# PE transposes queued and issued one at a time between the matmuls of later blocks, with the MLP's operand-combination times moved

A Trainium2 kernel in Tile, reviewed for correctness before it was run.

## The reference

~~~python
import math
import jax, jax.numpy as jnp
from jax import lax
import numpy as np
D_MODEL = 2048
BATCH = 1
SEQ = 256
DEPTH = 2
N_MIXERS = 2
N_MLA_LAYERS = (DEPTH + 1) // 2
N_SSM_LAYERS = DEPTH // 2
D_FF = 4 * D_MODEL
RMS_EPS = 1e-6
MLA_HEADS = 16
QK_NOPE_DIM = 128
QK_ROPE_DIM = 64
QK_HEAD_DIM = QK_NOPE_DIM + QK_ROPE_DIM
V_HEAD_DIM = 128
Q_LORA_RANK = 512
KV_LORA_RANK = 512
MLA_IN_DIM = Q_LORA_RANK + KV_LORA_RANK + QK_ROPE_DIM
ROPE_THETA = 10000.0
Q_BLOCK = 128
SSM_EXPAND = 2
SSM_D_INNER = SSM_EXPAND * D_MODEL
SSM_HEAD_DIM = 64
SSM_HEADS = SSM_D_INNER // SSM_HEAD_DIM
SSM_GROUPS = 8
SSM_HEADS_PER_GROUP = SSM_HEADS // SSM_GROUPS
SSM_STATE = 128
SSM_CONV_WIDTH = 4
SSM_CHUNK = 256
SSM_CONV_DIM = SSM_D_INNER + 2 * SSM_GROUPS * SSM_STATE
SSM_IN_DIM = SSM_D_INNER + SSM_CONV_DIM + SSM_HEADS
kernel_name = "hybrid_mla_mamba2_sqrelu_trunk"
def rms_norm(x, g):
    xf = x.astype(jnp.float32)
    y = xf * lax.rsqrt(jnp.mean(xf * xf, axis=-1, keepdims=True) + RMS_EPS)
    return (y * g.astype(jnp.float32)).astype(x.dtype)
def rope_tables(positions):
    inv_freq = ROPE_THETA ** (-jnp.arange(0, QK_ROPE_DIM, 2, dtype=jnp.float32) / QK_ROPE_DIM)
    ang = positions.astype(jnp.float32)[..., None] * inv_freq
    return jnp.cos(ang), jnp.sin(ang)
def apply_rope(x, cos, sin):
    x1, x2 = jnp.split(x, 2, axis=-1)
    c = cos[:, :, None, :].astype(x.dtype)
    s = sin[:, :, None, :].astype(x.dtype)
    return jnp.concatenate([x1 * c - x2 * s, x2 * c + x1 * s], axis=-1)
def causal_block_attention(q, k, v):
    B, S, H, Dq = q.shape
    n_blk = S // Q_BLOCK
    scale = Dq ** -0.5
    q_blocks = q.reshape(B, n_blk, Q_BLOCK, H, Dq).transpose(1, 0, 2, 3, 4)
    k_pos = jnp.arange(S)
    def one_block(args):
        blk_idx, q_blk = args
        s = jnp.einsum('bqhd,bkhd->bhqk', q_blk, k, preferred_element_type=jnp.float32) * scale
        q_pos = blk_idx * Q_BLOCK + jnp.arange(Q_BLOCK)
        mask = k_pos[None, :] <= q_pos[:, None]
        p = jax.nn.softmax(jnp.where(mask, s, -jnp.inf), axis=-1).astype(v.dtype)
        return jnp.einsum('bhqk,bkhd->bqhd', p, v)
    o = lax.map(one_block, (jnp.arange(n_blk), q_blocks))
    return o.transpose(1, 0, 2, 3, 4).reshape(B, S, H, v.shape[-1])
def mla_mixer(h, cos, sin, w_in, q_norm_g, w_uq, kv_norm_g, w_ukv, qn_g, kn_g, w_o):
    B, S, _ = h.shape
    a = h @ w_in
    c_q, c_kv, k_rope = jnp.split(a, [Q_LORA_RANK, Q_LORA_RANK + KV_LORA_RANK], axis=-1)
    q = (rms_norm(c_q, q_norm_g) @ w_uq).reshape(B, S, MLA_HEADS, QK_HEAD_DIM)
    kv = (rms_norm(c_kv, kv_norm_g) @ w_ukv).reshape(B, S, MLA_HEADS, QK_NOPE_DIM + V_HEAD_DIM)
    k_nope, v = jnp.split(kv, [QK_NOPE_DIM], axis=-1)
    k_rope = jnp.broadcast_to(k_rope[:, :, None, :], (B, S, MLA_HEADS, QK_ROPE_DIM))
    k = jnp.concatenate([k_nope, k_rope], axis=-1)
    q = rms_norm(q, qn_g)
    k = rms_norm(k, kn_g)
    q = jnp.concatenate([q[..., :QK_NOPE_DIM], apply_rope(q[..., QK_NOPE_DIM:], cos, sin)], axis=-1)
    k = jnp.concatenate([k[..., :QK_NOPE_DIM], apply_rope(k[..., QK_NOPE_DIM:], cos, sin)], axis=-1)
    o = causal_block_attention(q, k, v)
    return o.reshape(B, S, MLA_HEADS * V_HEAD_DIM) @ w_o
def causal_depthwise_conv(x, w, b):
    C = x.shape[-1]
    out = lax.conv_general_dilated(
        x, w[:, None, :], window_strides=(1,), padding=[(SSM_CONV_WIDTH - 1, 0)],
        dimension_numbers=('NWC', 'WIO', 'NWC'), feature_group_count=C)
    return out + b
def ssd_chunked_scan(x, dt, a, b, c):
    B, S, G, HG, P = x.shape
    N = b.shape[-1]
    L = math.gcd(S, SSM_CHUNK)
    nc = S // L
    xdt = x.astype(jnp.float32) * dt[..., None]
    log_a = dt * a
    def to_chunks(t):
        return t.reshape((B, nc, L) + t.shape[2:]).swapaxes(0, 1)
    xs = (to_chunks(xdt), to_chunks(log_a),
          to_chunks(b.astype(jnp.float32)), to_chunks(c.astype(jnp.float32)))
    tril = jnp.tril(jnp.ones((L, L), dtype=bool))
    def chunk_step(state, inp):
        x_c, la_c, b_c, c_c = inp
        cum = jnp.cumsum(la_c, axis=1)
        diff = cum[:, :, None] - cum[:, None, :]
        decay = jnp.exp(jnp.where(tril[None, :, :, None, None], diff, -jnp.inf))
        cb = jnp.einsum('blgn,bsgn->blsg', c_c, b_c)
        y_diag = jnp.einsum('blsgh,bsghp->blghp', cb[..., None] * decay, x_c)
        y_off = jnp.einsum('blgn,bghpn->blghp', c_c, state) * jnp.exp(cum)[..., None]
        decay_to_end = jnp.exp(cum[:, -1:] - cum)
        new_state = state * jnp.exp(cum[:, -1])[..., None, None] + jnp.einsum(
            'blgn,blghp->bghpn', b_c, x_c * decay_to_end[..., None])
        return new_state, y_diag + y_off
    state0 = jnp.zeros((B, G, HG, P, N), jnp.float32)
    _, ys = lax.scan(chunk_step, state0, xs)
    return ys.swapaxes(0, 1).reshape(B, S, G, HG, P)
def ssm_mixer(h, w_in, conv_w, conv_b, dt_bias, a_log, d_skip, norm_g, w_out):
    B, S, _ = h.shape
    zxbcdt = h @ w_in
    z, xbc, dt = jnp.split(zxbcdt, [SSM_D_INNER, SSM_D_INNER + SSM_CONV_DIM], axis=-1)
    xbc = jax.nn.silu(causal_depthwise_conv(xbc, conv_w, conv_b))
    xs, b_in, c_in = jnp.split(xbc, [SSM_D_INNER, SSM_D_INNER + SSM_GROUPS * SSM_STATE], axis=-1)
    xs = xs.reshape(B, S, SSM_GROUPS, SSM_HEADS_PER_GROUP, SSM_HEAD_DIM)
    b_in = b_in.reshape(B, S, SSM_GROUPS, SSM_STATE)
    c_in = c_in.reshape(B, S, SSM_GROUPS, SSM_STATE)
    dt = jax.nn.softplus(dt.astype(jnp.float32) + dt_bias.astype(jnp.float32))
    dt = dt.reshape(B, S, SSM_GROUPS, SSM_HEADS_PER_GROUP)
    a = -jnp.exp(a_log.astype(jnp.float32)).reshape(SSM_GROUPS, SSM_HEADS_PER_GROUP)
    y = ssd_chunked_scan(xs, dt, a, b_in, c_in)
    y = y + d_skip.astype(jnp.float32).reshape(SSM_GROUPS, SSM_HEADS_PER_GROUP)[..., None] * xs.astype(jnp.float32)
    y = y.reshape(B, S, SSM_D_INNER) * jax.nn.silu(z.astype(jnp.float32))
    y = y.reshape(B, S, SSM_GROUPS, SSM_D_INNER // SSM_GROUPS)
    y = y * lax.rsqrt(jnp.mean(y * y, axis=-1, keepdims=True) + RMS_EPS)
    y = (y.reshape(B, S, SSM_D_INNER) * norm_g.astype(jnp.float32)).astype(h.dtype)
    return y @ w_out
def squared_relu_mlp(h, w_in, w_out):
    u = jax.nn.relu(h @ w_in)
    return (u * u) @ w_out
def setup_inputs(seed: int = 0) -> dict:
    key = jax.random.key(seed)
    ks = jax.random.split(key, 24)
    f32 = jnp.float32
    res_scale = (2 * DEPTH) ** -0.5
    def w(k, shape, fan_in, scale=1.0):
        return jax.random.normal(k, shape, f32) * (scale * fan_in ** -0.5)
    def gain(k, shape):
        return 1.0 + 0.02 * jax.random.normal(k, shape, f32)
    NA, NB = N_MLA_LAYERS, N_SSM_LAYERS
    x = jax.random.normal(ks[0], (BATCH, SEQ, D_MODEL), f32)
    offset = jax.random.randint(ks[1], (BATCH, 1), 0, 4096, dtype=jnp.int32)
    positions = offset + jnp.arange(SEQ, dtype=jnp.int32)[None, :]
    dt0 = jnp.exp(jax.random.uniform(ks[17], (NB, SSM_HEADS), f32,
                                     minval=math.log(1e-3), maxval=math.log(1e-1)))
    return {
        "x": x,
        "positions": positions,
        "mix_norm_g": gain(ks[2], (DEPTH, D_MODEL)),
        "mlp_norm_g": gain(ks[3], (DEPTH, D_MODEL)),
        "mlp_w_in": w(ks[4], (DEPTH, D_MODEL, D_FF), D_MODEL),
        "mlp_w_out": w(ks[5], (DEPTH, D_FF, D_MODEL), D_FF, res_scale),
        "mla_w_in": w(ks[6], (NA, D_MODEL, MLA_IN_DIM), D_MODEL),
        "mla_q_norm_g": gain(ks[7], (NA, Q_LORA_RANK)),
        "mla_w_uq": w(ks[8], (NA, Q_LORA_RANK, MLA_HEADS * QK_HEAD_DIM), Q_LORA_RANK),
        "mla_kv_norm_g": gain(ks[9], (NA, KV_LORA_RANK)),
        "mla_w_ukv": w(ks[10], (NA, KV_LORA_RANK, MLA_HEADS * (QK_NOPE_DIM + V_HEAD_DIM)), KV_LORA_RANK),
        "mla_qk_norm_q": gain(ks[11], (NA, QK_HEAD_DIM)),
        "mla_qk_norm_k": gain(ks[12], (NA, QK_HEAD_DIM)),
        "mla_w_o": w(ks[13], (NA, MLA_HEADS * V_HEAD_DIM, D_MODEL), MLA_HEADS * V_HEAD_DIM, res_scale),
        "ssm_w_in": w(ks[14], (NB, D_MODEL, SSM_IN_DIM), D_MODEL),
        "ssm_conv_w": w(ks[15], (NB, SSM_CONV_WIDTH, SSM_CONV_DIM), SSM_CONV_WIDTH),
        "ssm_conv_b": 0.02 * jax.random.normal(ks[16], (NB, SSM_CONV_DIM), f32),
        "ssm_dt_bias": dt0 + jnp.log(-jnp.expm1(-dt0)),
        "ssm_a_log": jnp.log(jax.random.uniform(ks[18], (NB, SSM_HEADS), f32, minval=1.0, maxval=16.0)),
        "ssm_d": gain(ks[19], (NB, SSM_HEADS)),
        "ssm_norm_g": gain(ks[20], (NB, SSM_D_INNER)),
        "ssm_w_out": w(ks[21], (NB, SSM_D_INNER, D_MODEL), SSM_D_INNER, res_scale),
    }
def reference(x, positions, mix_norm_g, mlp_norm_g, mlp_w_in, mlp_w_out,
              mla_w_in, mla_q_norm_g, mla_w_uq, mla_kv_norm_g, mla_w_ukv,
              mla_qk_norm_q, mla_qk_norm_k, mla_w_o,
              ssm_w_in, ssm_conv_w, ssm_conv_b, ssm_dt_bias, ssm_a_log, ssm_d,
              ssm_norm_g, ssm_w_out):
    cos, sin = rope_tables(positions)
    for i in range(DEPTH):
        h = rms_norm(x, mix_norm_g[i])
        j = i // N_MIXERS
        if i % N_MIXERS == 0:
            mix = mla_mixer(h, cos, sin, mla_w_in[j], mla_q_norm_g[j], mla_w_uq[j],
                            mla_kv_norm_g[j], mla_w_ukv[j], mla_qk_norm_q[j],
                            mla_qk_norm_k[j], mla_w_o[j])
        else:
            mix = ssm_mixer(h, ssm_w_in[j], ssm_conv_w[j], ssm_conv_b[j], ssm_dt_bias[j],
                            ssm_a_log[j], ssm_d[j], ssm_norm_g[j], ssm_w_out[j])
        x = x + mix
        h = rms_norm(x, mlp_norm_g[i])
        x = x + squared_relu_mlp(h, mlp_w_in[i], mlp_w_out[i])
    return x
_drawn_inputs = setup_inputs
def setup_inputs(seed=0):
    import zlib
    import numpy as np
    out = dict(_drawn_inputs(seed))
    spreads = {}
    factors = {'mix_norm_g': 4.522,
     'mlp_norm_g': 3.376,
     'mla_q_norm_g': 8.0,
     'mla_kv_norm_g': 8.0,
     'mla_qk_norm_q': 8.0,
     'mla_qk_norm_k': 8.0,
     'ssm_conv_b': 27.01,
     'ssm_d': 64.0,
     'ssm_norm_g': 47.015}
    for name, (base, spread) in spreads.items():
        noise = np.random.default_rng([zlib.crc32(name.encode()), seed]).standard_normal(out[name].shape)
        drawn = base * np.exp(spread * noise) if base else spread * noise
        out[name] = __import__('jax').numpy.asarray(drawn.astype(out[name].dtype))
    for name, factor in factors.items():
        out[name] = (out[name] * factor).astype(out[name].dtype)
    return out
~~~

## The kernel before

This version passed the check below.

Parts that the change does not touch are left out, as marked.

~~~python
import math
from contextlib import ExitStack, nullcontext
import numpy as np
import concourse.bacc as bacc
import concourse.bass as bass
import concourse.tile as tile
from concourse import bass_utils, mybir
F32 = mybir.dt.float32
F32R = mybir.dt.float32r
I32 = mybir.dt.int32
AF = mybir.ActivationFunctionType
ALU = mybir.AluOpType
AX = mybir.AxisListType
PSUM = bass.MemoryType.PSUM
P = 128
S = 256
D = 2048
FF = 8192
EPS = 1e-6
HEADS = 16
UNITS = 8
HD = 192
GROUPS = 8
SCALE = HD ** -0.5
NEG = -1.0e30
MAGIC = 12582912.0
C_G0, C_GQ, C_GK, C_MQ, C_TRI, C_SEL = 0, 16, 208, 400, 528, 656
C_INV, C_DTB, C_ALOG, C_CW, C_CB, C_END = 720, 752, 816, 880, 1072, 1120
def inv_two_pi_parts():
# ... lines 30 to 32 left out
    for _ in range(5):
        e = math.floor(math.log2(float(rest)))
        step = Fraction(2) ** (e - 11)
        part = (rest / step).__floor__() * step
        parts.append(float(part))
        rest -= part
    return parts
# ... lines 40 to 45 left out
class Flow:
# ... lines 47 to 51 left out
    def fetch(self, ld, cuts=None, beside=None):
        n = ld.src.shape[-1]
        ld.tile = self.pools[ld.pool].tile([P, 1024], F32, tag=ld.pool, name=f"w{ld.pool}{self.loaded}")
# ... lines 55 to 58 left out
    def load(self, upto, cuts=None, beside=None):
        while self.loaded < min(upto, len(self.units)):
            for ld in self.units[self.loaded].loads:
                self.fetch(ld, cuts, beside)
            self.loaded += 1
    def halves(self, raw, n, step=None):
        nc = self.nc
        h = self.pools["wh"].tile([P, 1024], F32R, tag="wh", name=f"wh{self.done}")
        lo = self.pools["wl"].tile([P, 1024], F32R, tag="wl", name=f"wl{self.done}")
        for o in range(0, n, step or n):
            v = slice(o, o + (step or n))
            self.last = nc.scalar.activation(h[:, v], raw[:, v], AF.Copy)
            self.last_lo = nc.vector.tensor_tensor(lo[:, v], raw[:, v], h[:, v].bitcast(F32), ALU.subtract)
        return h, lo
    def narrow_halves(self, raw):
        nc = self.nc
        out = []
        for q, p in enumerate(("wh", "wl")):
            t = self.pools[p].tile([P, 1024], F32R, tag=p, name=f"{p}{self.done}")
# ... lines 78 to 80 left out
            nc.vector.tensor_tensor(v[:, :, 1], w, v[:, :, 0].bitcast(F32), ALU.subtract)
            out.append(t)
        return out
    def convert(self, upto):
        while self.done < min(upto, len(self.units)):
            self.load(self.done + 1)
            self.split[self.done] = self.units[self.done].make()
            self.done += 1
    def next(self, key):
# ... lines 90 to 93 left out
        self.at += 1
        return u, self.split.pop(j)
    def more(self, key):
        return self.at < len(self.units) and self.units[self.at].key == key
    def piece(self, key):
        while True:
            u, (h, lo) = self.next(key)
            n = u.nk * u.n
            end = not self.more(key)
            yield (u.nk, h[:, :n].rearrange("p (k n) -> p k n", k=u.nk),
                   lo[:, :n].rearrange("p (k n) -> p k n", k=u.nk), end)
            if end:
                return
def classical(key, src, nk=4, n=512):
    def units(flow):
# ... lines 109 to 112 left out
        for k in range(0, nk, 2):
            ld = Load("raw", src[:, k * n:(k + 2) * n])
            first = key == ("ain", "q", 0)
            out.append(Unit(key, 2, n, [ld], lambda ld=ld, f=first: flow.halves(ld.tile, 2 * n, 512 if f else None)))
        return out
    return units
# ... lines 119 to 123 left out
def seven(layer, p, src):
# ... lines 125 to 127 left out
    def unit(flow, name, d):
# ... lines 129 to 132 left out
        def make():
            if name == "N7":
# ... lines 135 to 138 left out
                return out
            if name == "N5" and d not in LATE5:
                add("b12", "b11", "b12")
                return halves("b12")
# ... lines 143 to 152 left out
                 "N7": lambda: [load("b12", B12, (0, 1)), load("b22", "raw", (1, 1))],
                 "M2": lambda: [load("M2", "raw", (1, 0))], "N3": lambda: [load("N3", "raw", (1, 1))]}
        return Unit(("s", layer, p, name, d), 2, 512, loads.get(name, list)(), make)
    return unit
class Trunk:
    def __init__(self, tc, ctx, d, out):
        self.tc, self.nc, self.d, self.out = tc, tc.nc, d, out
        nc = self.nc
        pool = lambda name, bufs, **kw: ctx.enter_context(tc.tile_pool(name=name, bufs=bufs, **kw))
        self.c = pool("const", 1)
        self.st = pool("stat", 24)
        self.res = pool("res", 1)
        self.xtp = pool("xt", 8)
        self.k4 = pool("k4", 8)
        self.s2 = pool("s2", 7)
        self.gb = pool("gb", 2)
        self.wp = {"raw": pool("raw", 6), "wh": pool("wh", 4), "wl": pool("wl", 4)}
        self.acc = pool("acc", 4, space=PSUM)
        self.sm = pool("sm", 2, space=PSUM)
        self.yp = pool("yp", 2, space=PSUM)
        self.queue, self.pump = [], None
        self.nsm = 0
        self.uid = 0
    def name(self, s):
        self.uid += 1
        return f"{s}_{self.uid}"
    def later(self, n, fn):
        self.queue.append([n, fn])
    def tick(self):
        ready = []
        for e in self.queue:
            e[0] -= 1
        ready = [e for e in self.queue if e[0] < 0]
        self.queue = [e for e in self.queue if e[0] >= 0]
        for e in ready:
            e[1]()
        if self.pump:
            self.pump()
    def drain(self):
        while self.queue:
            self.tick()
    def stat(self, n):
        return self.st.tile([P, 16], F32, tag="st", name=self.name("st"))[:, :n]
    def scratch(self):
        return self.s2.tile([P, 512], F32, tag="s2", name=self.name("s2"))
    def acc_tile(self):
        return self.acc.tile([P, 512], F32, tag="acc", name=self.name("acc"))
    def bank(self, wide=True):
        if wide == "acc":
            return self.acc_tile()
        self.nsm += 1
        if wide and self.nsm % 2:
            return self.yp.tile([P, 512], F32, tag="yp", name=self.name("yp"))
        return self.sm.tile([P, 512], F32, tag="sm", name=self.name("sm"))
    def ktile(self, pool, dt=F32R):
        return pool.tile([P, 4, 256], dt, tag=pool.name, name=self.name(pool.name))
    def rsqrt(self, ssq, n, width, eps=EPS, scale=None):
        nc = self.nc
        v, r = self.stat(n), self.stat(n)
        nc.vector.tensor_scalar(v, ssq, 1.0 / width, eps, ALU.mult, ALU.add)
        self.pow = nc.gpsimd.tensor_tensor(r, v, self.mhalf[:, :n], ALU.pow)
        return r
    def root(self, mean, more, n):
        v, r = self.stat(n), self.stat(n)
        self.nc.gpsimd.tensor_tensor(v, mean, more, ALU.add)
        self.pow = self.nc.gpsimd.tensor_tensor(r, v, self.mhalf[:, :n], ALU.pow)
        return r
    def square_sum(self, src, acc, scale=1.0):
        n = src.shape[-1]
        junk = self.scratch()
        self.nc.scalar.activation(junk[:, :n], src, AF.Square, scale=scale, accum_out=acc)
    def split_out(self, h, lo, src):
        self.nc.scalar.activation(h, src, AF.Copy)
        self.nc.vector.tensor_tensor(lo, src, h.bitcast(F32), ALU.subtract)
    def words(self, src, n, pool=None):
        if pool:
            q = pool.tile([P, n * P], F32R, tag="tr", name=self.name("tr"), bufs=4)
        else:
            q = self.s2.tile([P, 512], F32R, tag="s2", name=self.name("tr"))[:, :n * P]
        self.nc.gpsimd.dma_start(q.bitcast(F32), src[:, :n * P])
        return src, q, n
    def transposes(self, src, h, lo, t, wide=True):
        sl = slice(t * P, (t + 1) * P)
        self.transposed(src, h[:, :, sl], lo[:, :, sl], wide)
    def transposed(self, src, h, lo, wide=True):
        b = self.bank(wide)
        src, words, n = src if isinstance(src, tuple) else (src, None, 0)
        for j in range(4):
            v = slice(j * P, (j + 1) * P)
            if j < n:
                self.nc.tensor.transpose(b.bitcast(F32R)[:, v], words[:, v], self.ident_r)
            else:
                self.nc.tensor.transpose(b[:, v], src[:, v], self.ident)
        self.split_out(h, lo, b.rearrange("p (k n) -> p k n", k=4))
    def block(self, keys, lhs, n=512, accs=None, first=True, last=True, mid=None):
        nc = self.nc
        if accs is None:
            accs = [self.acc_tile() for _ in range(2)]
        kt = 0
        for ik, key in enumerate(keys):
            for nk, wh, wl, end in self.flow.piece(key):
                en = last and ik == len(keys) - 1 and end
                for q in range(nk):
                    for t in range(2):
                        ah, al = lhs(kt + q, t)
                        nc.tensor.matmul(accs[t][:, :n], ah, wh[:, q, :], start=first and kt + q == 0, stop=False)
                        nc.tensor.matmul(accs[t][:, :n], al, wh[:, q, :], start=False, stop=False)
                for q in range(nk):
                    for t in range(2):
                        nc.tensor.matmul(accs[t][:, :n], lhs(kt + q, t)[0], wl[:, q, :], start=False, stop=en and q == nk - 1)
                kt += nk
                if mid and not end:
                    mid()
            self.tick()
        return accs
    def narrow_block(self, key, tiles, then, lag=1):
        nc = self.nc
        w = [t.rearrange("p (k n) -> p k n", n=P) for t in self.flow.next(key)[1]]
        acc = self.bank(False)
        for kt in range(16):
            for i in range(2):
                nc.tensor.matmul(acc[:, :256], w[kt // 8][:, kt % 8], tiles[kt // 4][i][:, kt % 4],
                                 start=kt == 0 and i == 0, stop=kt == 15 and i == 1)
        s = self.scratch()
        nc.vector.tensor_copy(s[:, :256], acc[:, :256])
        def fold():
            b = self.bank(False)
            for t in range(2):
                nc.tensor.matmul(b[:, t * 64:(t + 1) * 64], s[:, t * P:(t + 1) * P], self.cst[:, C_SEL:C_SEL + 64],
                                 start=True, stop=True)
            then(b)
        self.later(lag, fold)
        self.tick()
    def from_tiles(self, tiles, off=0):
        def lhs(kt, t):
            h, lo = tiles[(kt + off) // 4]
            sl = slice(t * P, (t + 1) * P)
            return h[:, (kt + off) % 4, sl], lo[:, (kt + off) % 4, sl]
        return lhs
    def boundary_begin(self, gain, by_tile=False):
# ... lines 293 to 296 left out
    def gain_tile(self, src):
        t = self.gb.tile([P, 512], F32, tag="gb", name=self.name("gb"))
        self.nc.sync.dma_start(t, src)
        return t
    def finalize(self, nb, accs, wide=True):
        nc = self.nc
        g = self.gain_tile(self.nx_gain[nb])
        if not self.by_tile:
            self.nx[nb] = (self.ktile(self.xtp), self.ktile(self.xtp))
        elif nb % 2 == 0:
# ... lines 307 to 309 left out
        for t in range(2):
            if self.by_tile:
                h, lo = (v[:, 4 * (nb % 2):4 * (nb % 2) + 4] for v in self.nx[nb // 2, t])
            else:
                h, lo = (v[:, :, t * P:(t + 1) * P] for v in self.nx[nb])
            x = self.x[t][nb]
            nc.vector.tensor_tensor(x, accs[t], x, ALU.add)
# ... lines 317 to 320 left out
            if early:
                xg = self.words(xg, 4 - t)
            self.later(int(early), lambda h=h, lo=lo, xg=xg: self.transposed(xg, h, lo, wide))
    def boundary_end(self):
        self.xT = self.nx
# ... lines 326 to 340 left out
    def start(self, seq):
        nc, d = self.nc, self.d
        self.flow = Flow(nc, self.wp, seq, (6, 3))
        cst = self.c.tile([P, C_END], F32, name="cst")
        self.cst = cst
        self.ident_r = self.c.tile([P, P], F32R, name="ident")
        self.ident = self.ident_r.bitcast(F32)
        self.mhalf = self.c.tile([P, 16], F32, name="mhalf")
        warm = self.s2.tile([P, 512], F32R, tag="s2", name="warm")
        nc.vector.memset(warm.bitcast(F32), 1.0)
        bank = self.sm.tile([P, 512], F32, tag="sm", name="warmed")
        for _ in range(WARM):
            nc.tensor.matmul(bank, warm[:, :P], warm, start=True, stop=True)
        nc.gpsimd.memset(self.mhalf, -0.5)
        nc.scalar.dma_start(cst[:, C_G0:C_GQ], d["cst"][:, C_G0:C_GQ])
        nc.scalar.activation(self.stat(1), self.mhalf[:, :1], AF.Copy)
        raws = [self.ktile(self.k4, F32) for _ in range(4)]
        parts = [(0, slice(k, k + 1)) for k in range(4)] + [(1, slice(0, 2)), (1, slice(2, 4)), (2, slice(0, 4)), (3, slice(0, 4))]
        def some_x():
            j, k = parts.pop(0)
            nc.sync.dma_start(raws[j][:, k], d["xT"][j][:, k])
        self.flow.load(2, ((0, 512), (512, 1024)), some_x)
# ... lines 363 to 365 left out
        self.pos = self.c.tile([P, 2], I32, name="pos")
        self.x = [[self.res.tile([P, 512], F32, name=f"x{t}{n}") for n in range(4)] for t in range(2)]
        self.rs_pool = [self.c.tile([P, 4], F32, name=f"rs{i}") for i in range(2)]
        self.phase = 0
        self.xT = [(self.ktile(self.xtp), self.ktile(self.xtp)) for _ in range(4)]
        def split_x(j, ks):
            h, lo = self.xT[j]
            for k in ks:
                g = cst[:, C_G0 + 4 * j + k:C_G0 + 4 * j + k + 1]
                if (j, k) == (0, 0):
                    nc.vector.tensor_scalar(h[:, k], raws[j][:, k], g, None, ALU.mult)
                else:
                    nc.scalar.activation(h[:, k], raws[j][:, k], AF.Copy, scale=g)
                nc.vector.scalar_tensor_tensor(lo[:, k], raws[j][:, k], g, h[:, k].bitcast(F32), ALU.mult, ALU.subtract)
        split_x(0, (0,))
        self.flow.convert(1)
# ... lines 382 to 384 left out
        self.flow.load(7)
        one = self.scratch()
        nc.sync.dma_start(one[:, :P], d["one"])
        nc.gpsimd.tensor_copy(self.ident_r, one[:, :P])
        nc.sync.dma_start(cst[:, C_GQ:], d["cst"][:, C_GQ:])
        nc.sync.dma_start(self.pos, d["pos"])
# ... lines 391 to 402 left out
    def mlp(self, layer, gain):
        with ExitStack() as ctx:
            mp = ctx.enter_context(self.tc.tile_pool(name="mlp", bufs=1, reuse_waits="tile"))
            for name, n in (("rx", 4), ("ry", 1)):
                self.flow.pools[name] = ctx.enter_context(self.tc.tile_pool(name=name, bufs=n, reuse_waits="tile"))
            self.flow.ahead = (4, 3)
            self.mlp_body(mp, layer, gain)
    def combinations(self, mp, xa):
        nc = self.nc
        f, S = {}, {}
        def whole(i, t):
            pool = "rx" if len(f) < 3 else "ry"
            f[i, t] = self.flow.pools[pool].tile([P, 1024], F32, tag=pool, name=self.name("xf"))
            h, lo = (v.rearrange("p k n -> p (k n)").bitcast(F32) for v in xa[i, t])
            nc.vector.tensor_tensor(f[i, t], h, lo, ALU.add)
            return f[i, t]
        def put(name, src, pool):
            S[name] = [(self.ktile(self.xtp).rearrange("p a b -> p (a b)") if pool is None else
                        pool.tile([P, 1024], F32R, name=self.name("s" + name))).rearrange("p (k n) -> p k n", n=P)
                       for _ in range(2)]
            self.split_out(*[v.rearrange("p k n -> p (k n)") for v in S[name]], src)
        def less(out, a, b):
            nc.vector.tensor_tensor(out, a, b, ALU.subtract)
            return out
        def one():
            a21, a11 = whole(0, 1), whole(0, 0)
            a22 = whole(1, 1)
# ... lines 430 to 437 left out
        def three():
            put("N3", f[1, 0], None)
        return S, (one, two, three)
    def mlp_body(self, mp, layer, gain):
        nc = self.nc
        xa, rs = self.xT, self.rs
        us = {}
        def hidden(r, pp, j, t):
            nc.scalar.activation(r, r, AF.Square)
            if (pp, j) not in us:
                us[pp, j] = (self.ktile(self.k4), self.ktile(self.k4))
            h, lo = us[pp, j]
            if by_words(pp, j, t):
                r = self.words(r, 3, mp)
            return lambda wide: self.transposes(r, h, lo, t, wide)
        def relu(src, t):
            r = self.scratch()
# ... lines 455 to 458 left out
        def lhs_u(pp):
            return self.from_tiles([us[pp, 0], us[pp, 1]])
        S, steps = self.combinations(mp, xa)
        S["M1"], S["N4"], S["M2"] = xa[0, 0], xa[1, 1], xa[1, 0]
        out, bank, v, count = {}, {}, {}, {}
        due = []
        at = [0.0, 0.0]
        def when(us, fn):
            due.append((at[0] + us, fn))
        def move(us):
            at[0] += us
            for e in [e for e in due if e[0] <= at[0]]:
                due.remove(e)
                e[1]()
        def turn(r, p, j, t, us):
            fn = hidden(r, p, j, t)
            at[1] = max(at[0] + us + (COPY if by_words(p, j, t) else 0), at[1] + TR_GAP)
            due.append((at[1], lambda: fn(False)))
        def pair_of_banks(pool):
            return [pool.tile([P, 512], F32, tag=pool.name, name=self.name(pool.name)) for _ in range(2)]
        def products(accs, key, lhs, kt, first, last):
            u, (h, lo) = self.flow.next(key)
            for q in range(2):
                k = 2 * kt + q
                wh, wl = h[:, q * 512:(q + 1) * 512], lo[:, q * 512:(q + 1) * 512]
                for t, b in enumerate(accs):
                    ah, al = lhs(k, t)
                    nc.tensor.matmul(b, ah, wh, start=first and q == 0, stop=False)
                    nc.tensor.matmul(b, ah, wl, start=False, stop=False)
                    nc.tensor.matmul(b, al, wh, start=False, stop=last and q == 1)
        sub = lambda o, a, b: nc.vector.tensor_tensor(o, a, b, ALU.subtract)
        plus = lambda o, a, b: nc.vector.tensor_tensor(o, a, b, ALU.add)
        def relu_in_place(r, t):
            nc.scalar.activation(r, r, AF.Relu, scale=rs[t])
            return r
        def after(name, p):
            if name == "M1":
                v["m1"] = self.scratch()
                nc.scalar.activation(v["m1"], bank["M1"], AF.Copy)
            elif name in ("N5", "N6"):
                v[name] = p
                if v.get("N5") != p or v.get("N6") != p:
                    return
                w, c, e = (self.scratch() for _ in range(3))
                sub(w, bank["N6"], v["m1"])
                plus(c, bank["N5"], w)
                plus(w, bank["N7"], w)
                plus(e, bank["N7"], c)
                v["w"], v["c"] = w, c
                turn(relu_in_place(e, 1), p, 1, 1, TR[0])
            elif name == "N4":
                sub(v["w"], bank["N4"], v["w"])
                turn(relu_in_place(v["w"], 1), p, 0, 1, TR[1])
            elif name == "M2":
                plus(v["m1"], bank["M2"], v["m1"])
                turn(relu_in_place(v["m1"], 0), p, 0, 0, TR[2])
            elif name == "N3":
                plus(v["c"], bank["N3"], v["c"])
                turn(relu_in_place(v["c"], 0), p, 1, 0, TR[3])
        tokens = plan()
        inside = False
        when(5, steps[0])
        when(10, steps[1])
        for tok in tokens:
            key = (tok[0], layer) + tok[1:]
            if tok[0] == "s":
                _, p, name, d = tok
                if not inside:
                    inside = True
                    self.flow.ahead = (6, 3)
                if count.setdefault(name, 0) % 4 == 0:
                    pool = self.sm if name == "N7" else self.acc
                    bank[name] = pool.tile([P, 512], F32, tag=pool.name, name=self.name("st"))
                count[name] += 1
                products([bank[name]], key, lambda k, t: [x[:, k] for x in S[name]], d,
                         count[name] % 4 == 1, count[name] % 4 == 0)
                if count[name] % 4 == 0:
                    after(name, p)
                move(1.36)
            elif tok[0] == "c":
                _, p, j, o = tok
                if o == 0:
                    out["c"] = pair_of_banks(self.yp if j else self.acc)
                products(out["c"], key, lhs_x, o, o == 0, o == 7)
                if o == 7:
                    for t in range(2):
                        turn(relu(out["c"][t], t), p, j, t, TR[4])
                    if j:
                        when(3, steps[2])
                if o % 2:
                    self.tick()
                move(2.72)
            else:
# ... lines 552 to 555 left out
                if o == 3:
                    self.add_residual(nb, out.pop(nb))
                move(2.72)
        move(1e9)
        assert not self.queue
        if gain is not None:
            self.boundary_begin(gain)
        for nb in range(4):
# ... lines 564 to 567 left out
            accs = self.block(keys, lhs_u(7))
            if gain is not None:
                self.finalize(nb, accs)
            else:
                for t in range(2):
                    self.result(t, nb, slice(0, 512), accs[t])
        if gain is not None:
            self.boundary_end()
    def result(self, t, nb, cols, acc):
# ... lines 577 to 579 left out
    def last_block(self, keys, lhs):
        units = [(wh, wl) for key in keys for nk, wh, wl, end in self.flow.piece(key)]
        for t, cols in ((0, slice(0, 512)), (1, slice(0, 256)), (1, slice(256, 512))):
            acc = self.acc_tile()
            for i, (wh, wl) in enumerate(units):
# ... lines 585 to 590 left out
    def rope_tables(self, mp):
        nc = self.nc
        self.cc = mp.tile([P, 4, 64], F32, name="cc")
        self.ss = mp.tile([P, 4, 64], F32, name="ss")
        posf = self.stat(2)
        nc.vector.tensor_copy(posf, self.pos)
        ang = mp.tile([P, 2, 2, 32], F32, name="ang")
        inv = self.cst[:, C_INV:C_INV + 32]
        raw = mp.tile([P, 2, 32], F32, name="angr")
        for t in range(2):
            nc.vector.tensor_scalar(raw[:, t], inv, posf[:, t:t + 1], None, ALU.mult)
        hi = mp.tile([P, 2, 32], F32R, name="angh")
# ... lines 603 to 606 left out
        tot = mp.tile([P, 128], F32, name="angs")
        pr = mp.tile([P, 128], F32, name="angp")
        rd = mp.tile([P, 128], F32, name="angq")
# ... lines 610 to 647 left out
    def rope(self, mp, x):
# ... lines 649 to 651 left out
        a = mp.tile([P, 4, 64], F32, tag="ropea", name=self.name("ra"), bufs=1).rearrange("p (t h) f -> p t h f", t=2)[:, :, 0:m]
        b = mp.tile([P, 4, 64], F32, tag="ropeb", name=self.name("rb"), bufs=1).rearrange("p (t h) f -> p t h f", t=2)[:, :, 0:m]
# ... lines 654 to 656 left out
        nc.gpsimd.tensor_tensor(x, a, b, ALU.add)
    def latent(self, accs, gain, tiles, wide=True):
        nc = self.nc
        ssq = self.stat(2)
# ... lines 661 to 667 left out
        for t in range(2):
            cn = self.scratch()
            nc.vector.scalar_tensor_tensor(cn, accs[t], r2[:, t:t + 1], g, ALU.mult, ALU.mult)
            fns.append(lambda t=t, cn=cn: self.transposes(cn, tiles[0], tiles[1], t, wide))
        return fns
    def mla(self, gain):
        nc, d = self.nc, self.d
        with ExitStack() as ctx:
            mp = ctx.enter_context(self.tc.tile_pool(name="mla", bufs=1, reuse_waits="tile"))
            self.mla_body(mp, gain)
    def mla_body(self, mp, gain):
        nc, d = self.nc, self.d
        cq = [mp.tile([P, 4, 256], F32R, name=f"cq{i}") for i in range(2)]
        ckv = [mp.tile([P, 4, 256], F32R, name=f"ckv{i}") for i in range(2)]
        mk = mp.tile([P, 256], F32, name="mk")
# ... lines 683 to 691 left out
        kro = mp.tile([P, 2, 64], F32, name="kro")
        krss = mp.tile([P, 4], F32, name="krss")
        kraw = mp.tile([P, 2, 64], F32, name="kraw")
        eps4 = mp.tile([P, 4], F32, name="eps4")
# ... lines 696 to 711 left out
        U = [dict() for _ in range(UNITS)]
# ... lines 713 to 721 left out
        def q_norm(u):
            accs, r = U[u]["q"], U[u]["qr"]
            qn = mp.tile([P, 2, 2 * HD], F32, tag="qn", name=f"qn{u}", bufs=2)
# ... lines 725 to 731 left out
        def q_rope(u, ins=None):
            qn = U[u]["qn"]
            with self.tc.issue_after(ins) if ins else nullcontext():
                self.rope(mp, qn[:, :, 256:384].rearrange("p t (h f) -> p t h f", h=2))
                if u:
                    U[u]["qw"] = mp.tile([P, 2, 2 * HD], F32R, tag="qw", name=f"qw{u}", bufs=2)
                    nc.gpsimd.dma_start(U[u]["qw"].bitcast(F32), qn)
        def s0kv(u, mid=None):
            accs = self.block([("ukv", u)], ckvT, mid=mid)
            v = mp.tile([P, 2, 2, P], F32, tag="v", name=f"v{u}", bufs=3)
# ... lines 742 to 748 left out
        def k_norm(u):
            accs, r = U[u]["kv"], U[u]["kr"]
            kn = mp.tile([P, 2, 2 * HD], F32, tag="kn", name=f"kn{u}", bufs=2)
# ... lines 752 to 758 left out
        def s1(u, name):
# ... lines 760 to 764 left out
            for i in range(2):
                b = self.bank()
                parts = 2 - i
                for j in range(parts):
                    for t in range(2):
                        o = j * 256 + t * P
                        k = (2 * i + j) * P
                        if words is not None and (i, t) != (1, 1):
                            nc.tensor.transpose(b.bitcast(F32R)[:, o:o + P], words[:, t, k:k + P], self.ident_r)
                        else:
                            nc.tensor.transpose(b[:, o:o + P], src[:, t, k:k + P], self.ident)
                v = b[:, :parts * 256].rearrange("p (k n) -> p k n", k=parts)
                if i and name == "q":
                    for h in range(2):
                        r = slice(64 * h, 64 * h + 64)
                        nc.scalar.activation(dst[r, 2 + h], b[r, 0:256], AF.Copy)
                elif (i == 0) == (name == "q"):
# ... lines 782 to 785 left out
        def s2(u):
# ... lines 787 to 790 left out
            for h in range(2):
                b = self.bank()
                q0, q1 = qT[:, h], qT[:, 2 + h]
                k0, k1 = kT[:, h], kT[:, 2]
# ... lines 795 to 812 left out
        def s3(u):
            p = U[u]["p"]
            pT = self.ktile(self.xtp, F32).rearrange("p a b -> p (a b)")
            for h in range(2):
                b = self.bank()
                for i in range(3):
                    nc.tensor.transpose(b[:, i * P:(i + 1) * P], p[:, h * 384 + i * P:h * 384 + (i + 1) * P], self.ident)
# ... lines 820 to 824 left out
        def s4(u):
            pT, v = U[u]["pT"], U[u]["v"]
            b = self.bank()
            for h in range(2):
                o = h * 256
                nc.tensor.matmul(b[:, o:o + 256], v[:, 0, h], pT[:, h * 384:h * 384 + 256], start=True, stop=False)
                nc.tensor.matmul(b[:, o + P:o + 256], v[:, 1, h], pT[:, h * 384 + 256:h * 384 + 384], start=False, stop=True)
            h, lo = oT[u // 2]
            k = (u % 2) * 2
            self.split_out(h[:, k:k + 2], lo[:, k:k + 2], b.rearrange("p (k n) -> p k n", k=2))
            U[u].clear()
        lhs = self.from_tiles(oT)
# ... lines 837 to 840 left out
        s0q(1, [self.yp.tile([P, 512], F32, tag="yp", name=self.name("yp")) for _ in range(2)],
# ... lines 842 to 888 left out
    def ssm(self, gain):
        with ExitStack() as ctx:
            sp = ctx.enter_context(self.tc.tile_pool(name="ssm", bufs=1, reuse_waits="tile"))
            dp = ctx.enter_context(self.tc.tile_pool(name="cum", bufs=1, space=bass.MemoryType.DRAM))
            self.ssm_body(sp, dp, gain)
    def ssm_body(self, sp, dp, gain):
# ... lines 895 to 898 left out
        tri = sp.tile([P, 256], F32, name="tri")
        aneg = sp.tile([P, 64], F32, name="aneg")
        dt = sp.tile([P, 2, 64], F32, name="dt")
        pcum = sp.tile([P, 2, 64], F32, name="pcum")
        edge = sp.tile([P, 2, 64], F32, name="edge")
        cumD = dp.tile([64, S], F32, name="cumD")
# ... lines 905 to 915 left out
        taps = sp.tile([P, 2, 3, 512], F32, name="taps")
        xD = dp.tile([S + 3, GROUPS * 512], F32, name="xD")
# ... lines 918 to 924 left out
        def conv(ev, ct, dst, lag):
            def half(j):
                b = self.bank(early[0])
                for k in range(2):
                    for t in range(2):
# ... lines 930 to 945 left out
        def evac(accs):
            ev = []
            for t in range(2):
                e = self.scratch()
                nc.scalar.activation(e, accs[t], AF.Copy, scale=rs[t])
                ev.append(e)
            return ev
        def bc_block(name, i):
# ... lines 954 to 960 left out
        def dt_chain(b):
            pairs = [sp.tile([P, S], F32, tag="cm", name=f"dt{i}", bufs=4).rearrange("p (i t h) -> p i t h", i=2, t=2) for i in range(3)]
# ... lines 963 to 981 left out
            def cums():
                b = self.bank(False)
                nc.tensor.matmul(b[:64, 0:256], la[:, 0], tri, start=True, stop=False)
                nc.tensor.matmul(b[:64, P:256], la[:, 1], tri[:, 0:P], start=False, stop=True)
# ... lines 986 to 988 left out
            def back():
                b = self.bank(False)
                for t in range(2):
                    nc.tensor.transpose(b[:, t * 64:(t + 1) * 64], cum[:, t * P:(t + 1) * P], self.ident[:64, :64])
# ... lines 993 to 1001 left out
        def cb_group(g):
            B, C = fm["B", g // 4][:, g % 4], fm["C", g // 4][:, g % 4]
            b = self.bank(early[0])
            nc.tensor.matmul(b[:, 0:256], B[:, 0:P], C, start=True, stop=True)
            nc.tensor.matmul(b[:, 256:384], B[:, P:256], C[:, P:256], start=True, stop=True)
            t = sp.tile([P, 384], F32, tag="cb", name=f"cb{g}", bufs=5)
# ... lines 1008 to 1014 left out
        def x_block(g):
            cw = []
            def weights():
                cw.append(sp.tile([P, 2560], F32, tag="cw", name=f"cw{g}", bufs=1))
# ... lines 1019 to 1021 left out
            xt = sp.tile([P, 2, 512], F32, tag="xtm", name=f"xtm{g}", bufs=3)
# ... lines 1023 to 1047 left out
            def ahead():
                xg[g] = x
                dg = self.gain_tile(d["dsk"][g])
                for i in range(8):
                    hq.append((g, i, dg))
                heads_of = lambda v: v.rearrange("p (h f) -> p h f", h=8)
                spread = lambda v: v[:, 8 * g:8 * g + 8].unsqueeze(2).to_broadcast([P, 8, 64])
                xw = self.scratch()
                nc.gpsimd.tensor_tensor(heads_of(xw), heads_of(x[0]), spread(edge[:, 0]), ALU.mult)
                def across():
                    b = self.bank(False)
                    nc.tensor.matmul(b, cb[g][:, P:256], xw, start=True, stop=True)
                    far[g] = sp.tile([P, 512], F32, tag="far", name=f"far{g}", bufs=2)
# ... lines 1061 to 1069 left out
        def pump():
            for _ in range(2 if len(hq) > HEAD_BACKLOG else 1):
                if hq:
                    g, i, dg = hq.pop(0)
                    head(g, i, dg)
                    if i == 7:
                        break
        def head(g, i, dg):
            h = 8 * g + i
            cm = sp.tile([P, S], F32, tag="cm", name=f"cm{h}", bufs=4)
            nc.sync.dma_start(cm, cumD[h:h + 1].to_broadcast([P, S]))
            m = sp.tile([P, 256], F32, tag="mt", name=f"mt{h}", bufs=9)
# ... lines 1082 to 1085 left out
            for t in range(2):
                nc.vector.scalar_tensor_tensor(half(t), half(t), dt[:, t, h:h + 1], cb[g][:, 256 * t:256 * t + P],
                                               ALU.mult, ALU.mult)
            batch.append((i, half))
            if len(batch) < 8:
                return
            heads = batch[:]
            batch.clear()
            def products():
                y = [self.yp.tile([P, 512], F32, tag="yp", name=f"y{g}_{t}") for t in range(2)]
                for j, part in heads:
                    o = slice(j * 64, (j + 1) * 64)
                    for t in range(2):
                        for c in (slice(0, 64), slice(64, 128)):
                            nc.tensor.matmul(y[t][c, o], part(t)[:, c], xg[g][t][:, o], start=True, stop=True)
                for t in range(2):
# ... lines 1102 to 1114 left out
        def z_block(g):
# ... lines 1116 to 1119 left out
            for t in range(2):
                w = self.scratch()
                nc.scalar.activation(w, accs[t], AF.Tanh, scale=rsh[t])
                nc.vector.scalar_tensor_tensor(w, w, 1.0, accs[t], ALU.add, ALU.mult)
                ws.append(w)
            yT[g] = (self.ktile(self.k4), self.ktile(self.k4))
            def gate():
                if g not in ready:
                    self.later(0, gate)
                    return
# ... lines 1130 to 1174 left out
X_AT = (1, 2, 3, 3)
HEAD_BACKLOG = 4
SSM_ORDER = ["B0", "d0", "C0", "x0", "B1", "x1", "C1", "x2", "z0", "x3", "z1", "x4", "z2", "o0", "x5", "z3", "x6", "z4", "o1",
             "x7", "z5", "z6", "o2a", "z7", "o2b", "o3"]
B12 = "raw"
WARM = 9
LATE5 = ()
TR = (10, 8, 7, 7, 5)
TR_GAP = 4
COPY = 8
def by_words(p, j, t):
    return 0 < p < 7
PAUSE = 2.7
def merged(p, blocks):
    main = [(n, d) for d in range(4) for n in ("M1", "N7", "N5", "N6") if n != "N5" or d not in LATE5]
    late = [(n, d) for d in range(4) for n in ("N5", "N4") if n == "N4" or d in LATE5]
    second = [(n, d) for d in range(4) for n in ("M2",)] + [("N3", d) for d in range(4)]
# ... lines 1192 to 1197 left out
    def ready(n, d):
# ... lines 1199 to 1204 left out
        return True
    while main or late or second or units:
        op = next((q for q in (late, main, second) if q and ready(*q[0])), None)
        filler = t >= rest and len(units) > (4 if p == 7 and op else 0)
        if filler and (op is None or work > t * ve / pe - 2):
            b, o = units.pop(0)
            out.append(b + (o,))
            t, work = t + 2.72, work + 1.22
            if not units or units[0][0] != b:
                rest, work = t + (PAUSE if b[0] == "o" else 10), work + 1.37
        else:
            if op is None:
                op = late or second
            n, d = op.pop(0)
            out.append(("s", p, n, d))
            t, work = t + 1.36, work + (1.22 if n == "N5" and d in LATE5 else vector.get(n, 2.44))
            done[n, d] = t
# ... lines 1222 to 1232 left out
def sequence(d):
    seq = []
    add = lambda *a: seq.append(classical(*a))
    for q in range(4):
        add(("ain", "q", q), d["ain"][q, 0])
# ... lines 1238 to 1298 left out
def pieces(w, n=512):
    K, N = w.shape
# ... lines 1301 to 1305 left out
def kernel(x, positions, mix_norm_g, mlp_norm_g, mlp_w_in, mlp_w_out,
# ... lines 1307 to 1349 left out
    d = {k: nc.dram_tensor(k, v.shape, I32 if k == "pos" else F32, kind="ExternalInput").ap() for k, v in a.items()}
    out = nc.dram_tensor("out", (S, D), F32, kind="ExternalOutput").ap()
# ... lines 1352 to 1356 left out
~~~

## The change

Each group of four 128x128 transposes used to be emitted back to back, followed at once by its split into high and low parts. The change puts the four transposes in a FIFO, `drops`, and emits one after each matmul of `block` and `products`, so the tensor engine mixes them with accumulation work instead of running them as a lump. The PSUM bank is taken when the first transpose of a group is emitted, and the split follows the fourth. `drain` also empties the FIFO, and the first two operand-combination steps of the MLP move from 5 and 10 to 8 and 12 so that they follow the delayed transposes.

~~~diff
--- before.py
+++ after.py
@@ -170,8 +170,9 @@
         self.acc = pool("acc", 4, space=PSUM)
         self.sm = pool("sm", 2, space=PSUM)
         self.yp = pool("yp", 2, space=PSUM)
         self.queue, self.pump = [], None
+        self.drops = []
         self.nsm = 0
         self.uid = 0
     def name(self, s):
         self.uid += 1
@@ -190,8 +191,15 @@
             self.pump()
     def drain(self):
         while self.queue:
             self.tick()
+        self.flush()
+    def drip(self):
+        if self.drops:
+            self.drops.pop(0)()
+    def flush(self):
+        while self.drops:
+            self.drip()
     def stat(self, n):
         return self.st.tile([P, 16], F32, tag="st", name=self.name("st"))[:, :n]
     def scratch(self):
         return self.s2.tile([P, 512], F32, tag="s2", name=self.name("s2"))
@@ -234,17 +242,22 @@
     def transposes(self, src, h, lo, t, wide=True):
         sl = slice(t * P, (t + 1) * P)
         self.transposed(src, h[:, :, sl], lo[:, :, sl], wide)
     def transposed(self, src, h, lo, wide=True):
-        b = self.bank(wide)
         src, words, n = src if isinstance(src, tuple) else (src, None, 0)
-        for j in range(4):
-            v = slice(j * P, (j + 1) * P)
+        bank = []
+        def one(j):
+            if not bank:
+                bank.append(self.bank(wide))
+            b, v = bank[0], slice(j * P, (j + 1) * P)
             if j < n:
                 self.nc.tensor.transpose(b.bitcast(F32R)[:, v], words[:, v], self.ident_r)
             else:
                 self.nc.tensor.transpose(b[:, v], src[:, v], self.ident)
-        self.split_out(h, lo, b.rearrange("p (k n) -> p k n", k=4))
+            if j == 3:
+                self.split_out(h, lo, b.rearrange("p (k n) -> p k n", k=4))
+        for j in range(4):
+            self.drops.append(lambda j=j: one(j))
     def block(self, keys, lhs, n=512, accs=None, first=True, last=True, mid=None):
         nc = self.nc
         if accs is None:
             accs = [self.acc_tile() for _ in range(2)]
@@ -255,12 +268,15 @@
                 for q in range(nk):
                     for t in range(2):
                         ah, al = lhs(kt + q, t)
                         nc.tensor.matmul(accs[t][:, :n], ah, wh[:, q, :], start=first and kt + q == 0, stop=False)
+                        self.drip()
                         nc.tensor.matmul(accs[t][:, :n], al, wh[:, q, :], start=False, stop=False)
+                        self.drip()
                 for q in range(nk):
                     for t in range(2):
                         nc.tensor.matmul(accs[t][:, :n], lhs(kt + q, t)[0], wl[:, q, :], start=False, stop=en and q == nk - 1)
+                        self.drip()
                 kt += nk
                 if mid and not end:
                     mid()
             self.tick()
@@ -483,10 +499,13 @@
                 wh, wl = h[:, q * 512:(q + 1) * 512], lo[:, q * 512:(q + 1) * 512]
                 for t, b in enumerate(accs):
                     ah, al = lhs(k, t)
                     nc.tensor.matmul(b, ah, wh, start=first and q == 0, stop=False)
+                    self.drip()
                     nc.tensor.matmul(b, ah, wl, start=False, stop=False)
+                    self.drip()
                     nc.tensor.matmul(b, al, wh, start=False, stop=last and q == 1)
+                    self.drip()
         sub = lambda o, a, b: nc.vector.tensor_tensor(o, a, b, ALU.subtract)
         plus = lambda o, a, b: nc.vector.tensor_tensor(o, a, b, ALU.add)
         def relu_in_place(r, t):
             nc.scalar.activation(r, r, AF.Relu, scale=rs[t])
@@ -516,10 +535,10 @@
                 plus(v["c"], bank["N3"], v["c"])
                 turn(relu_in_place(v["c"], 0), p, 1, 0, TR[3])
         tokens = plan()
         inside = False
-        when(5, steps[0])
-        when(10, steps[1])
+        when(8, steps[0])
+        when(12, steps[1])
         for tok in tokens:
             key = (tok[0], layer) + tok[1:]
             if tok[0] == "s":
                 _, p, name, d = tok
~~~

## The check

The check is the build for the chip, then a run in the instruction-level simulator with its race detector on. The run must end, and the outputs must be finite and agree with the reference within bounds. The ways it can end:

A. it passes
B. a data race: two accesses to the same memory (SBUF, PSUM or DRAM) that nothing orders, a PSUM bank conflict among them
C. a semaphore race: a wait that different increments can meet, or an increment or clear that is not ordered with a wait and can change what the wait sees
D. deadlock or hang: instructions wait on each other for ever, whether the build finds the cycle, the simulator stops, or the run times out
E. NaN or inf turns up in an output or on the way
F. wrong values: finite, but they differ from the reference by more than the check allows
G. a read of memory that was never written or still holds another tile's data, or an access out of bounds
H. the build refuses the kernel: no space, an operand or instruction that the hardware rules do not allow, or a check of the builder such as low-precision accumulation
I. the chip stops the program with an error

## The review, before the run

Tile derives dependencies from the order in which code is emitted. The main risk is a consumer of `h` or `lo` emitted before the queued transposes and `split_out`. Such a read would see unwritten bytes or an earlier tile's bytes; it would not simply wait.

**Drip rate.** `block` drips 12 times per two-k-tile unit (8 in the first loop, 4 in the second). `products` drips 12 times with two accumulators and 6 times for a Strassen token. One `transposed` call adds 4 drops; a tile pair adds 8. One classical unit therefore clears a pair, and one Strassen token clears a group.

**Boundary into the MLP.** `finalize(3)` appears to use `later(0, ...)`, because the old `when(5, ...)` already needed it done by the first tick. That tick follows the products of `o == 1` and queues 8 drops. `move` then reaches 5.44. The old step 0 would have fired there and read `xa[1, 1]` too early. With 8 it fires at 8.16, after `o == 2` has dripped 12. `lhs_x` reaches block 3 only at `o == 6`. Step 1 fires at 13.6, before the first `s` token. Safe, provided block 2's drops were queued by the end of block 3's keys. With four k-tiles per key they are.

**Boundary into the SSM.** The first tick falls after a key of B0. Block 3 is read at k-tile 12, so at least one 12-drip unit lies between. `narrow_block` does not drip, but `d0` runs after B0.

**MLP hidden tiles.** `turn` spaces groups by `TR_GAP = 4`, and a Strassen token lasts 1.36 with 6 drips, so groups do not pile up.
- The last tile written is `us[p, 1]` from N3. It is read only by out-projection units 2 and 3, and units 0 and 1 drip 12 each.
- The bad case is N3's turn firing exactly at the end of unit 1, or M2's exactly before unit 0. With `COPY = 8`, N3 is due about 13.6 after the next `merged` call starts. The initial `rest` is not shown. If the next call opened with these units, about 8.2 to 10.9 would be bad; a value sized for the copies is safe.
- For `p == 7` there is no copy, and four out-projection units are held back. N3 fires after the fourth.
- Even if `move(1e9)` left that N3 group queued, `block(keys, lhs_u(7))` reads `us[7, 1]` only from k-tile 4, after 24 drips.

**SSM gates.** `o0`, `o1` and `o3` would read the newest group in the second four k-tiles, behind at least 12 drips.

**MLA latents.** This is the least trusted place. `latent` returns closures that now only queue, and their callers are not shown. If one runs immediately before the `uq` or `ukv` block that reads it, the first `lhs` is unwritten. The likely layout runs them during the kv block and around `s0q(1, ...)`, which uses `yp` accumulators and leaves 24 drips before `s0kv(0)`.

**PSUM slots.** Drops are FIFO. The 12-drip units finish whole groups, so a half-written bank rarely survives to a tick. In the MLP `turn` passes `False`, so transposes use `sm`; N7 holds one of its two slots and the other remains. No cycle found.

**Accumulation state.** Each group has its own PSUM tile, and a tile is padded to a bank, so transposes between matmuls do not clear another group's written bits. The Trainium skill's PSUM page limits that clearing to the bank written.

**PSUM access and races.** The ScalarE and VectorE reads in `split_out` are ordered through `h`. Tile derives semaphores from the new order.

**Closures and lifetimes.** `j=j` is bound, and `bank` is a fresh list per call. Sources in `s2` or the `tr` tag live only a few matmuls longer. MLP word copies stop at `p < 7`, so none outlives its pool.

**Numerics.** The same transposes and splits run, so values are unchanged.

Chances: A 0.64, B 0.02, C 0.01, D 0.08, E 0.03, F 0.03, G 0.15, H 0.03, I 0.01.

Forecast: A

## The result

The version passed the check. It also gave the right result on a Trainium2 chip.

## An earlier try

An earlier version of this change read memory that it had not written, or went out of bounds:

~~~text
RuntimeError: Attempt to read data for sbuf tensor xt_399_2883 (id: 574) accessed memory that's potentially conflicting with
  - xt_13_159 (line 216, 
~~~

From that version to this one:

~~~diff
--- before.py
+++ after.py
@@ -530,20 +530,20 @@
                 turn(relu_in_place(v["w"], 1), p, 0, 1, TR[1])
             elif name == "M2":
                 plus(v["m1"], bank["M2"], v["m1"])
                 turn(relu_in_place(v["m1"], 0), p, 0, 0, TR[2])
             elif name == "N3":
                 plus(v["c"], bank["N3"], v["c"])
                 turn(relu_in_place(v["c"], 0), p, 1, 0, TR[3])
         tokens = plan()
         inside = False
-        when(5, steps[0])
-        when(10, steps[1])
+        when(8, steps[0])
+        when(12, steps[1])
         for tok in tokens:
             key = (tok[0], layer) + tok[1:]
             if tok[0] == "s":
                 _, p, name, d = tok
                 if not inside:
                     inside = True
                     self.flow.ahead = (6, 3)
                 if count.setdefault(name, 0) % 4 == 0:
                     pool = self.sm if name == "N7" else self.acc
~~~

## Which parts matter

Each of these was run through the same check:

- the change without its part at lines 238 to 246 (from `b = self.bank(wide)`) of the kernel before: passed the check

## Why

The change turns four immediate transposes into queued closures: `self.drops.append(lambda j=j: one(j))`. Tile orders accesses by the order of emission. A queued transpose is therefore safe only if no reader of `h` or `lo` is emitted before the closure that runs `split_out`.

**Operand combinations of the MLP.** This is the place the runs decide.
- `finalize` registers its transposes with `self.later`, and `tick` runs them. In a classical token the order is `products`, then `if o % 2: self.tick()`, then `move(2.72)`.
- Suppose the first tokens are classical ones with `o` = 0, 1, 2 (`plan()` is not printed). At `o == 1` the tick fills `drops` with up to two groups, eight closures. `move` then brings `at[0]` to 5.44, and `when(5, steps[0])` fires with none of them emitted.
- Step 0 calls `whole(1, 1)`, which reads both halves of `xa[1, 1]`, block 3's included.
- With `when(8, ...)` the step fires at 8.16, after the products of `o == 2`. Those drip 2 x 2 x 3 = 12 times, more than eight.
- The second step also fired straight after a tick: time 10 is passed at 10.88, after the tick of `o == 3`. Groups queued at `o == 1` have been emitted by then. That tick adds boundary groups only if some still waited in `self.queue`, and the lines that set `early` are left out. Time 12 is passed at 13.6, after another twelve drips.

The earlier try differs from the passing version in these two numbers only. It stopped on a read of an `xt` tile whose memory potentially conflicts with another `xt` tile, which fits the count. No run separates the two numbers, so which step made the bad read, or whether both moves were needed, is open.

**The moved times on their own.** The run that kept the old immediate `transposed` passed with 8 and 12. The later combinations therefore still arrive before their readers. The fault lay in combining the queue with the old times.

**Drip supply.** `block` drips after every matmul: 12 times for two k-tiles, 24 for four. A Strassen token drips 6 times, enough for one group of four. `turn` keeps groups at least `TR_GAP = 4` apart on its clock. `move(1e9)` does not empty `drops`, but `lhs_u(7)` reaches `us[7, 1]` only at k-tile 4, after 24 drips.

**Code without drips.** `narrow_block` reads all 16 k-tiles and never drips. In `SSM_ORDER`, `d0` follows `B0`; that `d0` runs `narrow_block` and `B0` a `block` is inferred, since their calls are left out. With `d0` first and no tick or drain before it, block 3's transposes would still wait in `self.queue` when it reads them, in the kernel before as well (not run). `drain` now ends in `self.flush()`.

**PSUM.** A group takes its bank at its first transpose and frees it after the split behind `j == 3`. The queue is FIFO, so groups are emitted in the order they were queued. The bank is a separate tile from the accumulators. A transpose between a `start=True` matmul and its successors therefore cannot clear the open group's written-bits. The Trainium skill's PSUM page confines that clearing to the bank of the output.

**Closures and values.** `j=j` binds the index, and `bank` is a fresh list per call. A late-bound `j` would have run every closure as `j == 3` (not run). The same transposes and the same split run as before, so the numbers do not change.

The evidence does not show the margin at the left-out call sites. Among these are the MLA latent closures, the SSM gates and the spacing inside `merged`. The pass shows that the emitted order is right there, not by how many drips.

## On a chip

The check counts a PSUM bank conflict as a data race, and none was reported. The result shown states that this version also gave the right values on a Trainium2 chip. Nothing shown says how often it was run there, or whether the interleaving changed the time.

## The review in hindsight

The forecast was right. The deciding step was the clock walk: "The old step 0 would have fired there and read `xa[1, 1]` too early. With 8 it fires at 8.16, after `o == 2` has dripped 12." The earlier try confirms that the old times fail once transposes are queued.

The review gave no reason for the second move, and the printed code does not settle whether it was needed. The old 10 falls at 10.88, straight after the tick of `o == 3`, but groups queued at `o == 1`, as the review assumed for block 3, have been emitted by then.

For N3's turn it found a window of bad timings and closed it with "a value sized for the copies is safe", though the starting `rest` is not printed. That was a guess, not a check. The MLA latents were marked as resting on callers not shown, and G kept 0.15. That was fair. The SSM gates were stated without such a mark, though most of their code is left out.

## What to carry to other kernels

When work that was emitted at once becomes a queue drained by other code, list every reader of its outputs and count the drains emitted before that reader. Include readers fired by a hand-kept clock or a tick: here, with the queue and the old firing times the run read a tile whose memory conflicted with another tile's, and with later times it passed. Check also the routines that never drain the queue, since Tile orders a read only after writes already emitted.
